# Two-layer transformer trunk with differential, gated linear and memory attention

A Trainium2 kernel in Tile, and a series of changes to it. Each change is traced through the code, then its result is given.

The kernel runs two layers over 512 tokens of width 1024. Layer 0 has differential attention and layer 1 gated linear attention, each with attention over a 256-row memory and followed by an output projection and a gated convolutional FFN. Weights and activations are split into a high and a low F32R part, and each product of split operands is three matmuls that accumulate in a PSUM bank; the high part is made on ACT, the low part on DVE. TensorE runs in program order, and most of the attention layers' projection work sits in the `Filler` queue, from which `F.fill` releases units by credit and `F.need` up to a mark. Most temporaries share the `xs` tag with 40 slots, weight pieces rotate through `raw`, `whi` and `wlo`, and tracked tile accesses order the engines and release the slots.

## The inputs

The reference program's inputs, by name, type and shape:

~~~text
x: float32 [1, 512, 1024]
mem: float32 [1, 256, 1024]
rel_bias: float32 [32, 6]
attn_norm: float32 [2, 1024]
ffn_norm: float32 [2, 1024]
mem_norm: float32 [2, 1024]
w_in_diff: float32 [1, 1024, 2560]
diff_qk_norm: float32 [1, 2, 64]
diff_lambda: float32 [1, 4, 64]
diff_out_norm: float32 [1, 128]
w_in_gla: float32 [1, 1024, 2576]
gla_gate_w: float32 [1, 16, 384]
gla_gate_b: float32 [1, 384]
gla_out_norm: float32 [1, 192]
w_mem_kv: float32 [2, 1024, 512]
mem_qk_norm: float32 [2, 2, 64]
w_out: float32 [2, 1024, 1024]
w_up: float32 [2, 1024, 5632]
conv_w: float32 [2, 3, 5632]
conv_b: float32 [2, 5632]
w_down: float32 [2, 2816, 1024]
~~~

## The kernel

This version passes the check below.

~~~python
import math
from collections import deque
from contextlib import ExitStack
import concourse.bass as bass
import concourse.tile as tile
from concourse import mybir
from concourse._compat import with_exitstack
F32 = mybir.dt.float32
F32R = mybir.dt.float32r
I32 = mybir.dt.int32
AF = mybir.ActivationFunctionType
ALU = mybir.AluOpType
AX = mybir.AxisListType
PSUM = bass.MemoryType.PSUM
DRAM = bass.MemoryType.DRAM
D = 1024
S = 512
KT = D // 128
NB = S // 128
MEM = 256
DFF = 2816
NJ = 2 * DFF // 128
EPS = 1e-6
LAM_INIT = 0.8 - 0.6 * math.exp(-0.3 * 0)
WTILE = 1024
HALVES = (6, 5)
XS = 40
WB = 5
FA, FB = 3.0, 1.2
class Filler:
    def __init__(self):
        self.q = deque()
        self.credit = 0.0
    def add(self, cost, fn):
        self.q.append((cost, fn))
    def mark(self, name):
        self.q.append((0.0, name))
    def _pop(self):
        cost, fn = self.q.popleft()
        if isinstance(fn, str):
            return fn
        fn()
        self.credit -= cost
        return None
    def fill(self, us):
        self.credit = min(self.credit, 0.0) + us
        while self.q and (self.credit > 0 or isinstance(self.q[0][1], str)):
            self._pop()
    def need(self, name):
        if any(fn == name for _, fn in self.q):
            while self._pop() != name:
                pass
    def flush(self):
        while self.q:
            self._pop()
        self.credit = 0.0
@with_exitstack
def trunk(ctx, tc, x, mem, rel_bias, attn_norm, ffn_norm, mem_norm, w_in_diff, diff_qk_norm,
          diff_lambda, diff_out_norm, w_in_gla, gla_gate_w, gla_gate_b, gla_out_norm, w_mem_kv,
          mem_qk_norm, w_out, w_up, conv_w, conv_b, w_down, consts, onehot, out):
    nc = tc.nc
    mm = nc.tensor.matmul
    V, A, G = nc.vector, nc.scalar, nc.gpsimd
    perm = ctx.enter_context(tc.tile_pool(name="perm", bufs=1))
    xs = ctx.enter_context(tc.tile_pool(name="xs", bufs=1))
    wp = ctx.enter_context(tc.tile_pool(name="wp", bufs=2))
    cp = ctx.enter_context(tc.tile_pool(name="cp", bufs=4))
    ps = ctx.enter_context(tc.tile_pool(name="ps", bufs=2, space=PSUM))
    dr = ctx.enter_context(tc.tile_pool(name="dr", bufs=1, space=DRAM))
    ctx.enter_context(tc.manual_schedule(engines={mybir.EngineType.PE}))
    def bank(tag):
        return ps.tile([128, 512], F32, name=f"ps_{tag}", tag=tag)
    def xtile():
        return xs.tile([128, S], F32, name="xt", tag="xs", bufs=XS)
    def split_tiles(pool=None, tag="xs", bufs=XS):
        pool = pool or xs
        return (pool.tile([128, S], F32R, name=tag + "h", tag=tag, bufs=bufs),
                pool.tile([128, S], F32R, name=tag + "l", tag=tag, bufs=bufs))
    def small(name, bufs=None):
        return cp.tile([128, 16], F32, name=name, tag=name, bufs=bufs)
    def blk(b, w=128):
        return slice(w * b, w * b + w)
    C = perm.tile([128, 768], F32, name="C")
    ident, U, BEU = C[:, 0:128], C[:, 128:256], C[:, 256:384]
    MP, MF = C[:, 384:512].bitcast(I32), C[:, 512:640].bitcast(I32)
    ones = C[:, 640:768]
    A.dma_start(ident, consts[:, 0:128])
    eps = perm.tile([128, 1], F32, name="eps")
    V.memset(eps, EPS)
    def transpose(dst, src):
        n = src.shape[0]
        nc.tensor.transpose(dst, src, ident[:n, :n])
    def tables(name):
        tc.keep_in_program_order(A.preload_act_table_set(name))
    def newton(v, y, t):
        V.tensor_mul(t, y, y)
        V.scalar_tensor_tensor(t, t, -0.5, v, op0=ALU.mult, op1=ALU.mult)
        V.scalar_tensor_tensor(y, t, 1.5, y, op0=ALU.add, op1=ALU.mult)
    def rsqrt(src, n, inv, on_dve=False, y=None):
        v, t = small("rs_v")[:, :n], small("rs_t")[:, :n]
        y = small("rs_y")[:, :n] if y is None else y
        V.tensor_scalar(v, src, inv, EPS, op0=ALU.mult, op1=ALU.add)
        if on_dve:
            V.tensor_scalar(t.bitcast(I32), v.bitcast(I32), 1, None, op0=ALU.logical_shift_right)
            V.tensor_scalar(y.bitcast(I32), t.bitcast(I32), -1.0, 1597463007.0, op0=ALU.mult, op1=ALU.add)
            newton(v, y, t)
            newton(v, y, t)
        else:
            A.activation(y, src, AF.Ln, scale=inv, bias=eps)
            A.activation(y, y, AF.Exp, scale=-0.5)
        newton(v, y, t)
        return y
    plan, made = [], []
    K8 = tuple(range(KT))
    PASS = ((0, 1), (2, 3), (6, 7), (4, 5)), ((0, 1, 2, 6, 7), (3, 4, 5))
    def piece(key, src, ks, *ranges):
        plan.append((key, src, ks, ranges))
    for l in range(2):
        if l == 0:
            w = w_in_diff[0]
            piece(("qk", 0), w, K8, (0, 256), (768, 1024))
            piece(("vm", 0), w, K8, (1536, 1792), (2304, 2560))
            piece(("qk", 1), w, K8, (256, 512), (1024, 1280))
            piece(("kv", 0), w_mem_kv[0], K8, (0, 512))
            piece(("v", 1), w, K8, (1792, 2304))
            piece(("qk", 2), w, K8, (512, 768), (1280, 1536))
            piece(("kv", 1), w_mem_kv[1], K8, (0, 512))
        else:
            w = w_in_gla[0]
            piece(("gm", 1), w, K8, (2304, 2576))
            for c in range(5):
                piece(("g", c), w, K8, (512 * c, min(512 * c + 512, 2304)))
        for i, ks in enumerate(PASS[l]):
            for c in range(4):
                piece(("o", l, i, c), w_out[l], ks, (256 * c, 256 * c + 256))
        base = 0
        for nq in HALVES:
            for q in range(base, base + nq):
                piece(("ua", l, q), w_up[l], K8, (256 * q, 256 * q + 256))
                piece(("ug", l, q), w_up[l], K8, (DFF + 256 * q, DFF + 256 * q + 256))
            for c in range(4):
                piece(("dn", l, base, c), w_down[l], tuple(range(2 * base, 2 * base + 2 * nq)),
                      (256 * c, 256 * c + 256))
            base += nq
    def make_piece(hook=None):
        key, src, ks, ranges = plan[len(made)]
        src = src.rearrange("(k p) n -> p k n", p=128)
        w = sum(b - a for a, b in ranges)
        step = WTILE // w
        parts = []
        for i in range(0, len(ks), step):
            kk = ks[i:i + step]
            n = len(kk)
            raw, = (wp.tile([128, WTILE], F32, name="raw", tag="raw", bufs=3)[:, :n * w].rearrange(
                "p (k n) -> p k n", k=n),)
            hi, lo = (wp.tile([128, WTILE], F32R, name=t, tag=t, bufs=WB)[:, :n * w].rearrange(
                "p (k n) -> p k n", k=n) for t in ("whi", "wlo"))
            if hook is not None:
                hook(i // step)
            at = 0
            for c0, c1 in ranges:
                j = 0
                while j < n:
                    e = j + 1
                    while e < n and kk[e] == kk[e - 1] + 1:
                        e += 1
                    nc.sync.dma_start(raw[:, j:e, at:at + c1 - c0], src[:, kk[j]:kk[j] + e - j, c0:c1])
                    j = e
                at += c1 - c0
            A.copy(hi, raw)
            V.tensor_sub(lo, raw, hi.bitcast(F32))
            parts += [(hi[:, j], lo[:, j]) for j in range(n)]
        made.append(parts)
    used = [0]
    def weights(key):
        i = used[0]
        assert plan[i][0] == key, (plan[i][0], key)
        while len(made) < min(i + 2, len(plan)):
            make_piece()
        used[0] += 1
        parts, made[i] = made[i], None
        return parts
    def split(hi, lo, src, gain):
        A.activation(hi, src, AF.Copy, scale=gain)
        V.scalar_tensor_tensor(lo, src, gain, hi.bitcast(F32), op0=ALU.mult, op1=ALU.subtract)
    F = Filler()
    def gemm(sh, sl, nb, key, w, evac, hook=None):
        got, open_ = [], {}
        def unit(b, k0, k1):
            if not got:
                got.extend(weights(key))
            if k0 == 0:
                open_[b] = bank("mm")[:, :w]
            p = open_[b]
            for k in range(k0, k1):
                hi, lo = got[k]
                mm(p, sh[k][:, blk(b)], hi, start=k == 0, stop=False)
                mm(p, sh[k][:, blk(b)], lo, start=False, stop=False)
                mm(p, sl[k][:, blk(b)], hi, start=False, stop=k == KT - 1)
            if k1 == KT:
                if hook is not None and b == 0:
                    hook()
                evac(b, open_.pop(b))
        for b in range(nb):
            for k in range(0, KT, 2):
                F.add(6 * w / 2370.0, lambda b=b, k=k: unit(b, k, k + 2))
    def product(p, parts, n, pairs, ids=None):
        for i in range(len(parts)) if ids is None else ids:
            (hi, lo), (bh, bl) = parts[i], pairs[i]
            mm(p, hi[:, blk(n)], bh, start=i == 0, stop=False)
            mm(p, hi[:, blk(n)], bl, start=False, stop=False)
            mm(p, lo[:, blk(n)], bh, start=False, stop=i == len(parts) - 1)
    xT = [None] * KT
    xh, xl = [None] * KT, [None] * KT
    xres = dr.tile([KT, 128, S], F32, name="xres")
    bias_d = dr.tile([6, 128, 640], F32, name="bias_d")
    cols_a = perm.tile([128, 32], F32, name="cols_a")
    cols = perm.tile([128, 32], F32, name="cols")
    cv = [perm.tile([128, 4, NJ], F32, name=f"cv{l}") for l in range(2)]
    gw = perm.tile([17, 384], F32, name="gw")
    nlam = perm.tile([128, 1], F32, name="nlam")
    kmT = [perm.tile([128, 2, MEM], F32, name=f"kmT{l}") for l in range(2)]
    vm = [perm.tile([128, 2, MEM], F32, name=f"vm{l}") for l in range(2)]
    r_x = perm.tile([128, 3, 4], F32, name="r_x")
    r_mem = perm.tile([128, 2], F32, name="r_mem")
    def col(i, t=cols):
        return t[:, i:i + 1]
    c_attn = lambda l, k: col(8 * l + k, cols_a)
    c_mem = lambda l, k: col(16 + 8 * l + k, cols_a)
    c_ffn = lambda l, k: col(8 * l + k)
    c_dq, c_dk = col(16), col(17)
    c_mq = lambda l: col(18 + 2 * l)
    c_mk = lambda l: col(19 + 2 * l)
    c_do = col(22)
    c_go = lambda t: col(23 + t)
    def group_norm(pool, y, nb, ng, d, on_dve=False):
        ss = small("ss")
        for b in range(0, nb, 2):
            sq = xtile()[:, :2 * ng * d]
            A.activation(sq, y[:, b:b + 2].rearrange("p b n -> p (b n)"), AF.Square)
            V.reduce_sum(ss[:, b * ng:(b + 2) * ng], sq.rearrange("p (g d) -> p g d", d=d), axis=AX.X)
        r = rsqrt(ss[:, :nb * ng], nb * ng, 1.0 / d, on_dve)
        yv = y.rearrange("p b (g d) -> p (b g) d", d=d)
        V.tensor_mul(yv, yv, r.unsqueeze(2).to_broadcast([128, nb * ng, d]))
    def bias_and_lambda(ip):
        rb = ip.tile([32,6],F32,name='rb')
        lv, lp = ip.tile([128,256],F32,name='lv'), ip.tile([128,128],F32,name='lp').rearrange("p (a b) -> p a b", a=2)
        l2 = small("l2")[:, :2]
        nc.sync.dma_start(rb, rel_bias)
        parts = []
        for c in (slice(0, 512), slice(512, 640)):
            n = c.stop - c.start
            oh = ip.tile([32,n],F32,name=f'oh{n}')
            nc.sync.dma_start(oh, onehot[:, c])
            parts.append((c, n, oh))
        nc.sync.dma_start(lv, diff_lambda[0].rearrange("a b -> (a b)").partition_broadcast(128))
        def run(ip):
            for c, n, oh in parts:
                p = bank("lg")
                mm(p[:6, :n], rb, oh, start=True, stop=True)
                bs = ip.tile([6,n],F32,name=f'bs{n}')
                V.tensor_copy(bs, p[:6, :n])
                nc.sync.dma_start(bias_d[:, :, c], bs.unsqueeze(1).to_broadcast([6, 128, n]))
            lv4 = lv.rearrange("p (a c b) -> p a c b", a=2, c=2)
            V.tensor_mul(lp, lv4[:, :, 0], lv4[:, :, 1])
            V.reduce_sum(l2, lp, axis=AX.X)
            A.activation(l2, l2, AF.Exp)
            V.scalar_tensor_tensor(nlam, l2[:, 1:2], -LAM_INIT, l2[:, 0:1], op0=ALU.add, op1=ALU.subtract)
        return run
    tables("natural_log_exp_and_others")
    memT = [xtile() for _ in range(4)]
    first = [bank("mm"), bank("mm"), bank("sm"), bank("sm")]
    with tc.tile_pool(name="ini", bufs=1) as ip:
        rows_a = ip.tile([32, 128], F32, name="rows_a")
        rows = ip.tile([26, 128], F32, name="rows")
        mt = ip.tile([128, 2, D], F32, name="mt")
        xt = [ip.tile([128, NB, 256], F32, name=f"xt{j}") for j in range(4)]
        junk = ip.tile([128, D], F32, name="junk")
        nc.sync.dma_start(rows_a[0:16], attn_norm.rearrange("l (k p) -> (l k) p", p=128))
        nc.sync.dma_start(rows_a[16:32], mem_norm.rearrange("l (k p) -> (l k) p", p=128))
        def load_tokens(j):
            nc.sync.dma_start(xt[j], x[0].rearrange("(b p) n -> p b n", p=128)[:, :, blk(j, 256)])
        make_piece(load_tokens)
        for b in range(2):
            nc.sync.dma_start(mt[:, b], mem[0, blk(b)])
        A.dma_start(C[:, 128:768], consts[:, 128:768])
        run = bias_and_lambda(ip)
        G.dma_start(rows[0:16], ffn_norm.rearrange("l (k p) -> (l k) p", p=128))
        for c in range(2):
            G.dma_start(rows[16:18, blk(c, 64)], diff_qk_norm[0])
            G.dma_start(rows[18:22, blk(c, 64)], mem_qk_norm.rearrange("l j d -> (l j) d"))
        G.dma_start(rows[22:23], diff_out_norm)
        G.dma_start(rows[23:24], gla_out_norm[:, 0:128])
        G.dma_start(rows[24:25, 0:64], gla_out_norm[:, 128:192])
        G.dma_start(rows[24:25, 64:128], gla_out_norm[:, 0:64])
        G.dma_start(rows[25:26], gla_out_norm[:, 64:192])
        G.dma_start(gw[0:16], gla_gate_w[0])
        G.dma_start(gw[16:17], gla_gate_b)
        p = bank("lg")
        transpose(p[:, :32], rows_a)
        V.tensor_copy(cols_a, p[:, :32])
        def features(k):
            p = bank("tp")
            for b in range(NB):
                transpose(p[:, blk(b)], xt[k // 2][:, b, blk(k % 2)])
            xh[k], xl[k] = split_tiles()
            split(xh[k], xl[k], p, c_attn(0, k))
            xT[k] = xtile()
            A.copy(xT[k], p)
            nc.sync.dma_start(xres[k], xT[k])
        def mem_features(i):
            p = bank("lg")
            for j in range(2):
                for b in range(2):
                    transpose(p[:, 256 * j + 128 * b:256 * j + 128 * b + 128], mt[:, b, blk(2 * i + j)])
            A.copy(memT[i], p)
        sq4, ssx, ssm = small("ss4"), small("ss"), small("ss")
        features(0)
        parts = weights(("qk", 0))
        for k in range(KT):
            if k + 1 < KT:
                features(k + 1)
            if k >= 4:
                mem_features(k - 4)
            if k == 5:
                run(ip)
            hi, lo = parts[k]
            for b in range(NB):
                mm(first[b], xh[k][:, blk(b)], hi, start=k == 0, stop=False)
                mm(first[b], xh[k][:, blk(b)], lo, start=False, stop=False)
                mm(first[b], xl[k][:, blk(b)], hi, start=False, stop=k == KT - 1)
            if k % 2:
                j = k // 2
                A.activation(junk, xt[j].rearrange("p b n -> p (b n)"), AF.Square)
                V.reduce_sum(sq4[:, 4 * j:4 * j + 4], junk.rearrange("p (b n) -> p b n", b=NB), axis=AX.X)
        V.reduce_sum(ssx[:, :NB], sq4.rearrange("p (j b) -> p b j", b=NB), axis=AX.X)
        rsqrt(ssx[:, :NB], NB, 1.0 / D, y=r_x[:, 0])
        for b in range(2):
            A.activation(junk, mt[:, b], AF.Square, accum_out=ssm[:, b:b + 1])
        rsqrt(ssm[:, :2], 2, 1.0 / D, y=r_mem)
        p = bank("lg")
        transpose(p[:, :26], rows)
        V.tensor_copy(cols[:, :26], p[:, :26])
        for c in (c_dq, c_mq(0), c_mq(1)):
            V.tensor_scalar_mul(c, c, 0.125)
        V.tensor_scalar_mul(c_do, c_do, 1.0 - LAM_INIT)
        for t in range(3):
            V.tensor_scalar_mul(c_go(t), c_go(t), 0.5)
    def mem_kv(l):
        hs, ls = [None] * KT, [None] * KT
        km = [None]
        def operands():
            km[0] = xtile().rearrange("p (b n) -> p b n", b=2)
            for k in range(KT):
                if k % 2 == 0:
                    mh, ml = split_tiles()
                c = blk(k % 2, 256)
                hs[k], ls[k] = mh[:, c], ml[:, c]
                split(hs[k], ls[k], memT[k // 2][:, c], c_mem(l, k))
        def ev(b, p):
            A.activation(km[0][:, b], p[:, :256], AF.Copy, scale=r_mem[:, b:b + 1])
            A.activation(vm[l][:, b], p[:, 256:], AF.Copy, scale=r_mem[:, b:b + 1])
        def keys():
            F.need(f"kv{l}")
            p = bank("lg")
            for hp in range(2):
                for b in range(2):
                    transpose(p[:, 256 * hp + 128 * b:256 * hp + 128 * b + 128], km[0][:, b, blk(hp)])
            A.activation(kmT[l].rearrange("p a b -> p (a b)"), p, AF.Copy, scale=c_mk(l))
        gemm(hs, ls, 2, ("kv", l), 512, ev)
        F.add(0.0, lambda: group_norm(None, km[0], 2, 4, 64))
        F.mark(f"kv{l}")
        return operands, keys
    def conv_rows(pool, l):
        cw = conv_w[l].rearrange("t (j p) -> (t j) p", p=128)
        cr = [pool.tile([88, 128], F32, name="cr", bufs=4) for _ in range(2)]
        nc.sync.dma_start(cr[0], cw[0:88])
        nc.sync.dma_start(cr[1][0:44], cw[88:132])
        nc.sync.dma_start(cr[1][44:88], conv_b[l].rearrange("(j p) -> j p", p=128))
        return cr
    def conv_columns(cr, l):
        p = bank("tp")
        for q in range(2):
            transpose(p[:, blk(q, 88)], cr[q])
        V.tensor_copy(cv[l].rearrange("p a b -> p (a b)"), p[:, :176])
    class MemAttn:
        def __init__(self, pool, l, qm, mix, on_dve):
            self.pool, self.l, self.qm, self.mix, self.on_dve = pool, l, qm, mix, on_dve
            self.live = {}
        def norm(self):
            group_norm(self.pool, self.qm, NB, 4, 64, self.on_dve)
        def queries(self):
            self.qT = [xtile() for _ in range(2)]
            for hp in range(2):
                p = bank("tp")
                for b in range(NB):
                    transpose(p[:, blk(b)], self.qm[:, b, blk(hp)])
                A.activation(self.qT[hp], p, AF.Copy, scale=c_mq(self.l))
        def logits(self, u):
            b, j = divmod(u, 2)
            if j == 0:
                self.sm = small("smm")
            pl = bank("lg")
            hh = blk(j, 64)
            for hp in range(2):
                mm(pl[:, blk(hp, 256)], self.qT[hp][hh, blk(b)], kmT[self.l][hh, hp], start=True, stop=True)
            nm = small("nmm")
            V.tensor_reduce(nm[:, :2], pl.rearrange("p (a b) -> p a b", a=2), axis=AX.X, op=ALU.max, negate=True)
            pe = xtile()
            for hp in range(2):
                A.activation(pe[:, blk(hp, 256)], pl[:, blk(hp, 256)], AF.Exp, bias=nm[:, hp:hp + 1],
                             accum_out=self.sm[:, 2 * hp + j:2 * hp + j + 1])
            self.live[u] = pe, self.sm
        def turn(self, u):
            pe, sm = self.live[u]
            pt = bank("tp")
            for t in range(4):
                transpose(pt[:, blk(t)], pe[:, blk(t)])
            pT = xtile()
            V.tensor_copy(pT, pt)
            self.live[u] = pT, sm
        def values(self, u):
            b, j = divmod(u, 2)
            pT, sm = self.live.pop(u)
            if j == 0:
                self.po = bank("sm")
            po = self.po
            for hp in range(2):
                h = 2 * hp + j
                for kb in range(2):
                    mm(po[:, blk(h, 64)], pT[:, blk(2 * hp + kb)], vm[self.l][:, kb, blk(h, 64)],
                       start=kb == 0, stop=kb == 1)
            if j:
                rc = small("rcm")
                V.reciprocal(rc[:, :4], sm[:, :4])
                V.tensor_mul(self.qm[:, b].rearrange("p (h d) -> p h d", d=64),
                             po[:, :256].rearrange("p (h d) -> p h d", d=64),
                             rc[:, :4].unsqueeze(2).to_broadcast([128, 4, 64]))
        def finish(self):
            for hp in range(2):
                p = bank("tp")
                for b in range(NB):
                    transpose(p[:, blk(b)], self.qm[:, b, blk(hp)])
                mh, ml = split_tiles()
                split(mh, ml, p, 1.0)
                self.mix[6 + hp] = (mh, ml)
        def slot(self, t):
            if 0 <= t - 2 < 8:
                self.values(t - 2)
            if 0 <= t < 8:
                self.logits(t)
            if 0 <= t - 1 < 8:
                self.turn(t - 1)
            if t == 11:
                self.finish()
    def diff_layer(pool, mix):
        r = r_x[:, 0]
        qm = pool.tile([128, NB, MEM], F32, name="qm", bufs=1)
        v0 = pool.tile([128, NB, 256], F32, name="v0", bufs=1)
        v12 = pool.tile([128, NB, 512], F32, name="v12", bufs=1)
        vs = [v0, v12[:, :, 0:256], v12[:, :, 256:512]]
        qk = {}
        def halves(d0, d1):
            def ev(b, p):
                A.activation(d0[:, b], p[:, :256], AF.Copy, scale=r[:, b:b + 1])
                A.activation(d1[:, b], p[:, 256:], AF.Copy, scale=r[:, b:b + 1])
            return ev
        def project_qk(pr):
            qk[pr] = (pool.tile([128, NB, 256], F32, name="qs", bufs=1),
                      pool.tile([128, NB, 256], F32, name="ks", bufs=1))
            gemm(xh, xl, NB, ("qk", pr), 512, halves(*qk[pr]))
            F.mark(f"qk{pr}")
        heads = {}
        def norms(pr, i):
            F.need(f"qk{pr}")
            group_norm(pool, qk[pr][i], NB, 4, 64)
        def prepare(h):
            pr, j = divmod(h, 2)
            t2 = []
            for src, g, nm in zip(qk[pr], (c_dq, c_dk), ("qT", "kT")):
                dst = pool.tile([128, S], F32, name=nm, bufs=3)
                p = bank("tp")
                for b in range(NB):
                    transpose(p[:, blk(b)], src[:, b, blk(j)])
                A.activation(dst, p, AF.Copy, scale=g)
                t2.append(dst)
            sm = cp.tile([128, 16], F32, name="smd", tag="smd")
            heads[h] = dict(q=t2[0], k=t2[1], s2=sm.rearrange("p (m b) -> p m b", b=8),
                            nm=small("nmd"), rc=small("rcd"), v=vs[pr], j=j)
        live = {}
        def logits(u):
            h, i = divmod(u, 4)
            H = heads[h]
            nk = 128 * (i + 1)
            s2, nm, rc = H["s2"], H["nm"], H["rc"]
            if i == 0:
                bt = H["bt"] = pool.tile([128, S], F32, name="bt", bufs=2)
                src = bass.AP(tensor=bias_d.tensor, offset=bias_d[h].offset + 127, ap=[[639, 128], [1, 512]])
                nc.sync.dma_start(bt, src)
                G.memset(bt[0:64, 448:512], -1e30)
            e = []
            for m in range(2):
                hh = blk(m, 64)
                pl = bank("lg")
                mm(pl[:, :nk], H["q"][hh, blk(i)], H["k"][hh, :nk], start=True, stop=True)
                em = xtile()
                n1 = nm[:, 2 * i + m:2 * i + m + 1]
                V.tensor_tensor_reduce(
                    out=em[:, :nk], in0=pl[:, :nk], in1=H["bt"][:, 384 - 128 * i:512], scale=-1.0,
                    scalar=1e38, op0=ALU.add, op1=ALU.min, accum_out=n1)
                A.activation(em[:, :nk], em[:, :nk], AF.Exp, scale=-1.0, bias=n1,
                             accum_out=s2[:, m, i:i + 1])
                e.append(em)
            V.reciprocal(rc[:, 2 * i:2 * i + 1], s2[:, 1, i:i + 1])
            V.tensor_scalar(rc[:, 2 * i + 1:2 * i + 2], rc[:, 2 * i:2 * i + 1],
                            s2[:, 0, i:i + 1], nlam, op0=ALU.mult, op1=ALU.mult)
            V.scalar_tensor_tensor(e[1][:, :nk], e[1][:, :nk], rc[:, 2 * i + 1:2 * i + 2],
                                   e[0][:, :nk], op0=ALU.mult, op1=ALU.add)
            live[u] = e[1]
        def turn(u):
            i = u % 4
            nk = 128 * (i + 1)
            pt = bank("tp")
            for kb in range(i + 1):
                transpose(pt[:, blk(kb)], live[u][:, blk(kb)])
            wT = xtile()
            A.copy(wT[:, :nk], pt[:, :nk])
            live[u] = wT
        def values(u):
            h, i = divmod(u, 4)
            H = heads[h]
            if i == 0:
                F.need(f"v{h // 2}")
                H["po"] = bank("sm")
            po, wT = H["po"], live.pop(u)
            for kb in range(i + 1):
                mm(po[:, blk(i)], wT[:, blk(kb)], H["v"][:, kb, blk(H["j"])], start=kb == 0, stop=kb == i)
            if i == 3:
                rs = small("rs0")
                V.reciprocal(rs[:, :NB], H["s2"][:, 0, :NB])
                o = H["o"] = pool.tile([128, NB, 128], F32, name="o", bufs=2)
                V.tensor_mul(o, po.rearrange("p (b d) -> p b d", d=128),
                             rs[:, :NB].unsqueeze(2).to_broadcast([128, NB, 128]))
                group_norm(pool, o, NB, 1, 128)
        def finish(h):
            p = bank("tp")
            for b in range(NB):
                transpose(p[:, blk(b)], heads[h]["o"][:, b])
            mh, ml = split_tiles()
            split(mh, ml, p, c_do)
            mix[h] = (mh, ml)
        qk[0] = (pool.tile([128, NB, 256], F32, name="qs", bufs=1),
                 pool.tile([128, NB, 256], F32, name="ks", bufs=1))
        ev = halves(*qk[0])
        for b in range(NB):
            ev(b, first[b])
        norms(0, 0)
        norms(0, 1)
        gemm(xh, xl, NB, ("vm", 0), 512, halves(v0, qm))
        F.mark("v0")
        F.fill(10.0)
        prepare(0)
        F.fill(1.2)
        prepare(1)
        ma = MemAttn(pool, 0, qm, mix, False)
        M0 = 12
        for t in range(28):
            if t == 0:
                project_qk(1)
                ops0, keys0 = mem_kv(0)
                gemm(xh, xl, NB, ("v", 1), 512, lambda b, p: A.activation(
                    v12[:, b], p, AF.Copy, scale=r[:, b:b + 1]))
                F.mark("v1")
                project_qk(2)
                ops1, keys1 = mem_kv(1)
            if t == 8:
                ma.norm()
            if t == 9:
                keys0()
            if t == 2:
                ops0()
            if t == 11:
                ops1()
            if t == 22:
                keys1()
            if t == 8:
                crs = [conv_rows(pool, l) for l in range(2)]
            if t in (18, 22):
                conv_columns(crs[t // 4 - 4], t // 4 - 4)
            if t == 14:
                load_x()
                out_proj(0, mix, 0, None)
            if t in (20, 24):
                out_proj(0, mix, t // 4 - 4, None)
            f = FA if t < 14 else FB
            if t == 11:
                ma.queries()
            if t < 24:
                logits(t)
            if 0 <= t - 2 < 24:
                values(t - 2)
            F.fill(f)
            if t in (5, 6, 13, 14):
                norms((t + 3) // 8, (t + 3) % 8)
            if 0 <= t - 1 < 24:
                turn(t - 1)
            ma.slot(t - M0)
            F.fill(f)
            if t in (7, 8, 15, 16):
                prepare(2 * (t // 7) + (t + 1) % 8)
            if t % 4 == 3 and t >= 7:
                finish(t // 4 - 1)
        F.flush()
    def gla_layer(pool, mix, acc):
        r = r_x[:, 2]
        qm = pool.tile([128, NB, MEM], F32, name="qm", bufs=1)
        q = pool.tile([128, NB, 384], F32, name="q", bufs=1)
        k = pool.tile([128, NB, 384], F32, name="k", bufs=1)
        v = pool.tile([128, NB, 768], F32, name="gv", bufs=1)
        rr = pool.tile([128, NB, 768], F32, name="rr", bufs=1)
        la = pool.tile([128, NB, 384], F32, name="la", bufs=1)
        gl = pool.tile([128, NB, 16], F32, name="gl", bufs=1)
        glT = xtile()[:17]
        rq, rh = small("rq"), small("rh")
        def scales():
            token_rsqrt(acc, 2, True)
            V.tensor_scalar_mul(rq[:, :NB], r, 96.0 ** -0.5)
            V.tensor_scalar_mul(rh[:, :NB], r, 0.5)
        def copy(dst, src, b, sc=r):
            A.activation(dst, src, AF.Copy, scale=sc[:, b:b + 1])
        def ev_gl(b, p):
            copy(gl[:, b], p[:, :16], b)
            copy(qm[:, b], p[:, 16:], b)
        def ev_r(b, p, off, w):
            th = xtile()[:, :w]
            d = rr[:, b, off:off + w]
            A.activation(th, p, AF.Tanh, scale=rh[:, b:b + 1])
            copy(d, p, b)
            V.scalar_tensor_tensor(d, th, 1.0, d, op0=ALU.add, op1=ALU.mult)
        def ev0(b, p):
            copy(q[:, b], p[:, :384], b, rq)
            copy(k[:, b, :128], p[:, 384:], b)
        def ev1(b, p):
            copy(k[:, b, 128:], p[:, :256], b)
            copy(v[:, b, :256], p[:, 256:], b)
        gemm(xh, xl, NB, ("gm", 1), 272, ev_gl, scales)
        F.flush()
        gemm(xh, xl, NB, ("g", 0), 512, ev0)
        gemm(xh, xl, NB, ("g", 1), 512, ev1)
        F.mark("qk")
        gemm(xh, xl, NB, ("g", 2), 512, lambda b, p: copy(v[:, b, 256:], p, b))
        F.mark("v")
        gemm(xh, xl, NB, ("g", 3), 512, lambda b, p: ev_r(b, p, 0, 512))
        F.mark("r0")
        gemm(xh, xl, NB, ("g", 4), 256, lambda b, p: ev_r(b, p, 512, 256))
        F.mark("r1")
        ma = MemAttn(pool, 1, qm, mix, True)
        G.memset(glT, 1.0)
        F.fill(1.0)
        p = bank("tp")
        for b in range(NB):
            transpose(p[:16, blk(b)], gl[:, b])
        V.tensor_copy(glT[:16], p[:16])
        ma.norm()
        F.fill(2.0)
        for b in range(NB):
            pz = bank("lg")
            mm(pz[:, :384], glT[:, blk(b)], gw, start=True, stop=True)
            t = xtile()[:, :384]
            A.activation(t, pz[:, :384], AF.Abs)
            A.activation(t, t, AF.Exp, scale=-1.0)
            A.activation(t, t, AF.Ln, bias=1.0)
            V.scalar_tensor_tensor(la[:, b], pz[:, :384], 0.0, t, op0=ALU.min, op1=ALU.subtract)
            F.fill(1.5)
        tables("exp_and_others")
        ma.queries()
        F.fill(2.0)
        for t in range(12):
            ma.slot(t)
            F.fill(2.4)
        two = [[xtile()[:96] for _ in range(2)] for _ in range(2)]
        ie, ed, qi, ke, ki = (xtile()[:96] for _ in range(5))
        s = xtile()
        kd, o_ = {}, {}
        def decays(h):
            eg = two[0][h % 2]
            hs = blk(h, 96)
            pg, pd = bank("lg"), bank("lg")
            for b in range(NB):
                mm(pg[:96, blk(b)], la[:, b, hs], U, start=True, stop=True)
                mm(pd[:96, blk(b)], la[:, b, hs], BEU, start=True, stop=True)
            A.activation(eg, pg[:96], AF.Exp, scale=1.0 / 16)
            A.activation(ie, pg[:96], AF.Exp, scale=-1.0 / 16)
            A.activation(ed, pd[:96], AF.Exp, scale=1.0 / 16)
        def products(h):
            eg, qe = two[0][h % 2], two[1][h % 2]
            hs = blk(h, 96)
            pq, pk = bank("tp"), bank("tp")
            for b in range(NB):
                transpose(pq[:96, blk(b)], q[:, b, hs])
            for b in range(NB):
                transpose(pk[:96, blk(b)], k[:, b, hs])
            V.tensor_mul(qe, pq[:96], eg)
            V.tensor_mul(ki, pk[:96], ie)
            V.tensor_mul(qi, pq[:96], ie)
            V.tensor_mul(ke, pk[:96], eg)
            V.tensor_mul(ed, pk[:96], ed)
        def scores(h):
            qe = two[1][h % 2]
            G.memset(s, 0.0)
            sv = s.rearrange("p (b n) -> p b n", b=NB)
            for a_, b_, M in ((ki, qe, MP), (ke, qi, MF)):
                pp = bank("lg")
                for b in range(NB):
                    mm(pp[:, blk(b)], a_[:, blk(b)], b_[:, blk(b)], start=True, stop=True)
                V.copy_predicated(sv, M.unsqueeze(1).to_broadcast([128, NB, 128]),
                                  pp.rearrange("p (b n) -> p b n", b=NB))
        def turn_keys(h):
            pt = bank("tp")
            for b in range(NB):
                transpose(pt[:, blk(b, 96)], ed[:, blk(b)])
            kd[h] = pool.tile([128, NB, 96], F32, name="kd", bufs=1)
            A.copy(kd[h].rearrange("p b d -> p (b d)"), pt[:, :384])
        state = {}
        def states(h, b2):
            eg = two[0][h % 2]
            if h:
                F.need("v")
            pkv = bank("lg"), bank("lg")
            for c in range(2):
                for b in (2 * b2, 2 * b2 + 1):
                    if 2 * b + c < 7:
                        mm(pkv[c][:96, blk(b % 2, 192)], kd[h][blk(c, 64), b], v[blk(c, 64), b, blk(h, 192)],
                           start=True, stop=True)
            for n in range(4 * b2, min(4 * b2 + 4, 7)):
                b, c = divmod(n, 2)
                sl = pkv[c][:96, blk(b % 2, 192)]
                sn = pool.tile([96, 192], F32, name="st", bufs=4)
                if n == 0:
                    V.tensor_copy(sn, sl)
                else:
                    V.scalar_tensor_tensor(sn, state[n - 1], eg[:, 64 * n + 63:64 * n + 64], sl,
                                           op0=ALU.mult, op1=ALU.add)
                state[n] = sn
        def outputs(h, b2):
            qe = two[1][h % 2]
            hv = blk(h, 192)
            if b2 == 0:
                o_[h] = pool.tile([128, NB, 192], F32, name="go", bufs=2)
            po = bank("sm")
            for b in (2 * b2, 2 * b2 + 1):
                oc = blk(b % 2, 192)
                if b:
                    mm(po[:, oc], s[:, blk(b)], v[:, b, hv], start=True, stop=False)
                else:
                    for c in range(2):
                        mm(po[blk(c, 64), oc], s[:, blk(c, 64)], v[:, b, hv], start=True, stop=c == 0)
                for c in range(2):
                    n = 2 * b + c
                    if n:
                        mm(po[blk(c, 64), oc], qe[:, blk(n, 64)], state[n - 1], start=False, stop=True)
            A.copy(o_[h][:, 2 * b2:2 * b2 + 2].rearrange("p b d -> p (b d)"), po[:, :384])
        def gate(pair):
            F.need(f"r{pair}")
            for h in (2 * pair, 2 * pair + 1):
                V.tensor_mul(rr[:, :, blk(h, 192)], rr[:, :, blk(h, 192)], o_[h])
        def finish(pair):
            for t in range(3 * pair, 3 * pair + 3):
                p = bank("tp")
                for b in range(NB):
                    transpose(p[:, blk(b)], rr[:, b, blk(t)])
                mh, ml = split_tiles()
                split(mh, ml, p, c_go(t % 3))
                mix[t] = (mh, ml)
        f = 2.5
        decays(0)
        F.need("qk")
        F.fill(f)
        products(0)
        F.fill(f)
        for h in range(4):
            scores(h)
            F.fill(f)
            turn_keys(h)
            if h < 3:
                decays(h + 1)
            F.fill(f)
            states(h, 0)
            F.fill(f)
            if h == 2:
                gate(0)
            outputs(h, 0)
            states(h, 1)
            if h < 3:
                products(h + 1)
            F.fill(f)
            outputs(h, 1)
            group_norm(pool, o_[h], NB, 1, 192, True)
            F.fill(f)
            if h == 2:
                finish(0)
                load_x()
                out_proj(1, mix, 0, None)
        gate(1)
        F.fill(22.0)
        finish(1)
        F.flush()
    def load_x():
        for k in range(KT):
            xT[k] = xtile()
            nc.sync.dma_start(xT[k], xres[k])
    def update(n, p, gain, acc):
        V.tensor_add(xT[n], xT[n], p)
        if gain is None:
            return
        xh[n], xl[n] = split_tiles()
        split(xh[n], xl[n], xT[n], gain(n))
        sq = xtile()
        A.activation(sq, xT[n], AF.Square)
        if acc[0] is not None:
            (V if n == KT - 1 else G).tensor_add(sq, sq, acc[0])
        acc[0] = sq
    def token_rsqrt(acc, i, on_dve):
        p = bank("sm")
        for b in range(NB):
            mm(p[:, b:b + 1], acc[0][:, blk(b)], ones[:, 0:1], start=True, stop=True)
        return rsqrt(p[:, :NB], NB, 1.0 / D, on_dve, y=r_x[:, i])
    def out_proj(l, mix, part, acc):
        ks = PASS[l][part]
        got = {}
        def unit(c, n, i):
            if i == 0:
                if n == 0:
                    got[c] = weights(("o", l, part, c))
                got["p"] = bank("mm")
            p = got["p"]
            product(p, got[c], n, [mix[k] for k in ks], (i,))
            if i == len(ks) - 1:
                update(2 * c + n, p, None if acc is None else (lambda k: c_ffn(l, k)), acc)
        for c in range(4):
            for n in range(2):
                for i in range(len(ks)):
                    F.add(0.65, lambda c=c, n=n, i=i: unit(c, n, i))
    def ffn(pool, l, acc):
        rB = pool.tile([128, S], F32, name="rB", bufs=1)
        us = [pool.tile([128, S + 2], F32, name=f"u{i}", bufs=1) for i in range(4)]
        for u in us:
            G.memset(u[:, 0:2], 0.0)
        nu = [0]
        def up(parts, n):
            i = nu[0]
            nu[0] += 1
            p = bank("mm" if i % 4 < 2 else "sm")
            product(p, parts, n, list(zip(xh, xl)))
            return p, us[i % 4]
        def conv(p, u, j):
            V.tensor_mul(u[:, 2:], p, rB)
            c = pool.tile([128, S], F32, name="cvo", bufs=6)
            A.activation(c, u[:, 2:], AF.Identity, scale=cv[l][:, 2, j:j + 1], bias=cv[l][:, 3, j:j + 1])
            V.scalar_tensor_tensor(c, u[:, 1:S + 1], cv[l][:, 1, j:j + 1], c, op0=ALU.mult, op1=ALU.add)
            V.scalar_tensor_tensor(c, u[:, 0:S], cv[l][:, 0, j:j + 1], c, op0=ALU.mult, op1=ALU.add)
            return c
        def row_scales(r):
            p = bank("sm")
            for b in range(NB):
                dg = pool.tile([128, 128], F32, name="dg", bufs=2)
                V.tensor_scalar_mul(dg, ident, r[:, b:b + 1])
                mm(p[:, blk(b)], ones, dg, start=True, stop=True)
            A.copy(rB, p)
        base = 0
        for half, nq in enumerate(HALVES):
            mids = []
            for q in range(base, base + nq):
                wa = weights(("ua", l, q))
                wg = None
                for n in range(2):
                    ua = up(wa, n)
                    wg = wg or weights(("ug", l, q))
                    if q == 0 and n == 0:
                        r = token_rsqrt(acc, 1, False)
                    ug = up(wg, n)
                    if q == 0 and n == 0:
                        row_scales(r)
                    ca = conv(*ua, 2 * q + n)
                    cg = conv(*ug, 22 + 2 * q + n)
                    A.activation(cg, cg, AF.Silu)
                    V.tensor_mul(ca, ca, cg)
                    mh, ml = split_tiles() if len(mids) < 7 else split_tiles(pool, "mid", 14)
                    A.copy(mh, ca)
                    V.tensor_sub(ml, ca, mh.bitcast(F32))
                    mids.append((mh, ml))
            last = half == 1
            if last and l == 0:
                tables("natural_log_exp_and_others")
            acc2 = [None]
            todo = []
            def to_out(c):
                for n in range(2):
                    ot = xtile()
                    p = bank("mm" if n == 0 else "sm")
                    for b in range(NB):
                        transpose(p[:, blk(b)], xT[2 * c + n][:, blk(b)])
                    if n:
                        A.copy(ot, p)
                    else:
                        V.tensor_copy(ot, p)
                    nc.sync.dma_start(out[0, :, blk(2 * c + n)].rearrange("(b p) n -> p b n", p=128),
                                      ot.rearrange("p (b n) -> p b n", b=NB))
            for c in range(4):
                pn = bank("lg"), bank("tp")
                parts = weights(("dn", l, base, c))
                for n in range(2):
                    product(pn[n], parts, n, mids)
                    if n == 0 and todo:
                        to_out(todo.pop())
                for n in range(2):
                    update(2 * c + n, pn[n], (lambda k: c_attn(1, k)) if last and l == 0 else None, acc2)
                    if last and l == 0:
                        nc.sync.dma_start(xres[2 * c + n], xT[2 * c + n])
                if last and l == 1:
                    todo.append(c)
            if todo:
                to_out(todo.pop())
            base += nq
        return acc2
    acc = None
    for l in range(2):
        with tc.tile_pool(name=f"at{l}", bufs=2) as pool:
            mix = [None] * 8
            if l == 0:
                diff_layer(pool, mix)
            else:
                gla_layer(pool, mix, acc)
            acc = [None]
            out_proj(l, mix, len(PASS[l]) - 1, acc)
            F.flush()
        with tc.tile_pool(name=f"ff{l}", bufs=2) as pool:
            acc = ffn(pool, l, acc)
_INS = ["x", "mem", "rel_bias", "attn_norm", "ffn_norm", "mem_norm", "w_in_diff", "diff_qk_norm",
        "diff_lambda", "diff_out_norm", "w_in_gla", "gla_gate_w", "gla_gate_b", "gla_out_norm",
        "w_mem_kv", "mem_qk_norm", "w_out", "w_up", "conv_w", "conv_b", "w_down"]
def _constants():
    import numpy as np
    i = np.arange(128)
    same = (i[:, None] // 64) == (i[None, :] // 64)
    le = i[:, None] <= i[None, :]
    c = np.zeros((128, 768), np.float32)
    c[:, 0:128] = np.eye(128)
    c[:, 128:256] = same & le
    c[:, 256:384] = same & ~le
    c[:, 384:512] = same & le
    c[:, 512:640] = same & ~le
    c[:, 640:768] = 1.0
    rel = np.arange(640) - 511
    n = np.abs(rel)
    large = 8 + sum((n >= t).astype(np.int64) for t in (12, 16, 23, 32, 46, 64, 91))
    bucket = np.where(n < 8, n, large) + np.where(rel > 0, 16, 0)
    onehot = (np.arange(32)[:, None] == bucket[None, :]).astype(np.float32)
    return c, onehot
def kernel(**inputs):
    import numpy as np
    import concourse.bacc as _bacc
    import concourse.tile as _tile
    from concourse.bass_utils import run_bass_kernel_spmd as _run
    nc = _bacc.Bacc("TRN2", target_bir_lowering=False, num_devices=1)
    arrays, args = {}, []
    c, onehot = _constants()
    named = [(n, inputs[n]) for n in _INS] + [("consts", c), ("onehot", onehot)]
    for name, a in named:
        a = np.ascontiguousarray(a)
        arrays[f"in_{name}_dram"] = a
        args.append(nc.dram_tensor(f"in_{name}_dram", a.shape, mybir.dt.from_np(a.dtype),
                                   kind="ExternalInput").ap())
    args.append(nc.dram_tensor("out_0_dram", (1, S, D), F32, kind="ExternalOutput").ap())
    with _tile.TileContext(nc) as tc:
        trunk(tc, *args)
    r = _run(nc, [arrays], core_ids=[0])
    return r.results[0]["out_0_dram"]
~~~

## The check

Each version is built for the chip and then run in the instruction-level simulator with its race detector on. The run must end, and the outputs must be finite and agree with the reference within bounds. A version can fail by a data race (a PSUM bank conflict among them), a semaphore race, a deadlock, NaN or inf, wrong values, a read of memory that it has not written, or a refusal by the build. The simulator fills memory that was never written with NaN and refuses most reads of bytes that still belong to an earlier tile. Tile gives a tile its slot at its first write; tiles of one tag take their slots in the order in which the code first writes them, while other ready work may be reordered; a deadlock over slots is found when the kernel is built.

## Change 1, to the kernel above

~~~diff
--- before.py
+++ after.py
@@ -26,7 +26,6 @@
 HALVES = (6, 5)
 XS = 40
 WB = 5
-FA, FB = 3.0, 1.2
 class Filler:
     def __init__(self):
         self.q = deque()
@@ -181,8 +180,9 @@
         parts, made[i] = made[i], None
         return parts
     def split(hi, lo, src, gain):
-        A.activation(hi, src, AF.Copy, scale=gain)
+        i = A.activation(hi, src, AF.Copy, scale=gain)
         V.scalar_tensor_tensor(lo, src, gain, hi.bitcast(F32), op0=ALU.mult, op1=ALU.subtract)
+        return i
     F = Filler()
     def gemm(sh, sl, nb, key, w, evac, hook=None):
         got, open_ = [], {}
@@ -242,23 +242,23 @@
         r = rsqrt(ss[:, :nb * ng], nb * ng, 1.0 / d, on_dve)
         yv = y.rearrange("p b (g d) -> p (b g) d", d=d)
         V.tensor_mul(yv, yv, r.unsqueeze(2).to_broadcast([128, nb * ng, d]))
-    def bias_and_lambda(ip):
-        rb = ip.tile([32,6],F32,name='rb')
-        lv, lp = ip.tile([128,256],F32,name='lv'), ip.tile([128,128],F32,name='lp').rearrange("p (a b) -> p a b", a=2)
+    def bias_and_lambda():
+        rb = xtile()[:32, :6]
+        lv, lp = xtile()[:, :256], xtile()[:, :128].rearrange("p (a b) -> p a b", a=2)
         l2 = small("l2")[:, :2]
         nc.sync.dma_start(rb, rel_bias)
         parts = []
         for c in (slice(0, 512), slice(512, 640)):
             n = c.stop - c.start
-            oh = ip.tile([32,n],F32,name=f'oh{n}')
+            oh = xtile()[:32, :n]
             nc.sync.dma_start(oh, onehot[:, c])
             parts.append((c, n, oh))
         nc.sync.dma_start(lv, diff_lambda[0].rearrange("a b -> (a b)").partition_broadcast(128))
-        def run(ip):
+        def run():
             for c, n, oh in parts:
                 p = bank("lg")
                 mm(p[:6, :n], rb, oh, start=True, stop=True)
-                bs = ip.tile([6,n],F32,name=f'bs{n}')
+                bs = xtile()[:6, :n]
                 V.tensor_copy(bs, p[:6, :n])
                 nc.sync.dma_start(bias_d[:, :, c], bs.unsqueeze(1).to_broadcast([6, 128, n]))
             lv4 = lv.rearrange("p (a c b) -> p a c b", a=2, c=2)
@@ -284,7 +284,7 @@
         for b in range(2):
             nc.sync.dma_start(mt[:, b], mem[0, blk(b)])
         A.dma_start(C[:, 128:768], consts[:, 128:768])
-        run = bias_and_lambda(ip)
+        run = bias_and_lambda()
         G.dma_start(rows[0:16], ffn_norm.rearrange("l (k p) -> (l k) p", p=128))
         for c in range(2):
             G.dma_start(rows[16:18, blk(c, 64)], diff_qk_norm[0])
@@ -304,7 +304,7 @@
             for b in range(NB):
                 transpose(p[:, blk(b)], xt[k // 2][:, b, blk(k % 2)])
             xh[k], xl[k] = split_tiles()
-            split(xh[k], xl[k], p, c_attn(0, k))
+            tc.keep_in_program_order(split(xh[k], xl[k], p, c_attn(0, k)))
             xT[k] = xtile()
             A.copy(xT[k], p)
             nc.sync.dma_start(xres[k], xT[k])
@@ -323,7 +323,7 @@
             if k >= 4:
                 mem_features(k - 4)
             if k == 5:
-                run(ip)
+                run()
             hi, lo = parts[k]
             for b in range(NB):
                 mm(first[b], xh[k][:, blk(b)], hi, start=k == 0, stop=False)
@@ -331,7 +331,7 @@
                 mm(first[b], xl[k][:, blk(b)], hi, start=False, stop=k == KT - 1)
             if k % 2:
                 j = k // 2
-                A.activation(junk, xt[j].rearrange("p b n -> p (b n)"), AF.Square)
+                tc.keep_in_program_order(A.activation(junk, xt[j].rearrange("p b n -> p (b n)"), AF.Square))
                 V.reduce_sum(sq4[:, 4 * j:4 * j + 4], junk.rearrange("p (b n) -> p b n", b=NB), axis=AX.X)
         V.reduce_sum(ssx[:, :NB], sq4.rearrange("p (j b) -> p b j", b=NB), axis=AX.X)
         rsqrt(ssx[:, :NB], NB, 1.0 / D, y=r_x[:, 0])
@@ -585,29 +585,30 @@
                 keys1()
             if t == 8:
                 crs = [conv_rows(pool, l) for l in range(2)]
-            if t in (18, 22):
-                conv_columns(crs[t // 4 - 4], t // 4 - 4)
+            if t in (15, 16):
+                conv_columns(crs[t - 15], t - 15)
             if t == 14:
                 load_x()
                 out_proj(0, mix, 0, None)
             if t in (20, 24):
                 out_proj(0, mix, t // 4 - 4, None)
-            f = FA if t < 14 else FB
+            f = 2.8 if t < 14 else 1.3
+            if t in (7, 15):
+                prepare(t // 4 + 1)
+                prepare(t // 4 + 2)
             if t == 11:
                 ma.queries()
             if t < 24:
                 logits(t)
+            if t in (5, 6, 13, 14):
+                norms((t + 3) // 8, (t + 3) % 8)
             if 0 <= t - 2 < 24:
                 values(t - 2)
             F.fill(f)
-            if t in (5, 6, 13, 14):
-                norms((t + 3) // 8, (t + 3) % 8)
             if 0 <= t - 1 < 24:
                 turn(t - 1)
             ma.slot(t - M0)
             F.fill(f)
-            if t in (7, 8, 15, 16):
-                prepare(2 * (t // 7) + (t + 1) % 8)
             if t % 4 == 3 and t >= 7:
                 finish(t // 4 - 1)
         F.flush()
~~~

It moves the `bias_and_lambda` temporaries into the `xs` pool, pins the prologue's ACT splits and squares in program order, and reschedules `norms`, `prepare`, `conv_columns` and fill amounts in `diff_layer`. Two things are to be checked: whether every `xs` tile in the prologue can get a slot under the pinned ACT order, and whether the paired `prepare` calls find free `qT` and `kT` slots.

The prologue takes from the `xs` tag 4 `memT` tiles, 5 temporaries of `bias_and_lambda`, 3 tiles in each of 8 `features(k)` and 2 `bs`: 35 against `XS = 40`. At step 7 `prepare(2)` and `prepare(3)` take the third `qT` slot and that of head 0, last read by `logits(3)`; at step 15 only head 3 still needs its tiles. Both places hold.

The `whi` tag has `WB = 5` slots. `("qk", 0)` is 512 wide, so `step = WTILE // w` is 2 and its 8 slices fill 4 slots. After `features(0)`, `weights(("qk", 0))` also makes `("vm", 0)`, 4 more parts. Its first `A.copy(hi, raw)` takes slot 5; its second needs a slot of `("qk", 0)`.

The earliest of those is freed by the matmuls of `k` = 1, which read `xh[1]`. The ACT half of `split` in `features(1)` writes `xh[1]`, and `tc.keep_in_program_order` holds it behind the four copies. The copy waits for the slot, the slot for the matmul, the matmul for the split, and the split for the copy: a closed circle.

Verdict: it deadlocks.

Result: the version deadlocked.

~~~text
DeadlockException: Deadlock detected!
Tile whi_197 (needed by I-201, InstTensorCopy from kernel.py::169) is waiting for a slot of tag 'whi' (without tag= or offset=, a tile's tag is its name) of pool 'wp' (bufs=5); all of that tag's slots are held by whi_115, whi_123, whi_131, whi_139, whi_190.
Tile raw_523 (needed by I-526, InstDMACopy from kernel.py::166) is waiting for a slot of tag 'raw' (without tag= or offset=, a tile's tag is its name) of pool 'wp' (bufs=3); all of that tag's slots are held by raw_196, raw_203, raw_210.
If the tiles on a line above must be live at the same time, raise bufs= for their tag or give some of them another tag.
  line 976, in kernel: with _tile.TileContext(nc) as tc:
~~~

## Change 2, to the kernel above

~~~diff
--- before.py
+++ after.py
@@ -26,7 +26,7 @@
 HALVES = (6, 5)
 XS = 40
 WB = 5
-FA, FB = 3.0, 1.2
+FA, FB = 2.8, 1.3
 class Filler:
     def __init__(self):
         self.q = deque()
@@ -585,14 +585,17 @@
                 keys1()
             if t == 8:
                 crs = [conv_rows(pool, l) for l in range(2)]
-            if t in (18, 22):
-                conv_columns(crs[t // 4 - 4], t // 4 - 4)
+            if t in (15, 16):
+                conv_columns(crs[t - 15], t - 15)
             if t == 14:
                 load_x()
                 out_proj(0, mix, 0, None)
             if t in (20, 24):
                 out_proj(0, mix, t // 4 - 4, None)
-            f = FA if t < 14 else FB
+            f = 2.8 if t < 14 else 1.3
+            if t in (7, 15):
+                prepare(t // 4 + 1)
+                prepare(t // 4 + 2)
             if t == 11:
                 ma.queries()
             if t < 24:
~~~

It adds paired `prepare` calls before `logits` at steps 7 and 15 beside the existing later calls, moves `conv_columns` to steps 15 and 16, and changes the fill amounts. Two things are to be checked: whether repeated `prepare` calls always find free slots among three `qT` and `kT` buffers, and whether `qs` and `ks` stay intact until the last `prepare` that reads them.

The calls now run in the order `prepare(2)`, `prepare(3)`, `logits(7)`, `prepare(2)` in step 7 and `prepare(3)` at the end of step 8. At the first pair only head 1 still needs its `qT` and `kT`; head 0 was last read by `logits(3)`, so two of three slots are free. The repeated calls replace `heads[2]` before `logits(8)` and `heads[3]` before `logits(12)`. The first copies are never read and have no later accessor, so each repeat finds a slot. Heads 4 and 5 go the same way: at step 15 only head 3 is live, and the repeats end before `logits(16)` and `logits(20)`.

`qs` and `ks` have `bufs=1`. A 512-wide unit costs 1.296; 11.2 of fill before the loop and 5.6 per step give 48 units by the end of step 8, where pair 1 is read last. Pair 2's first `evac` is in unit 60, after 16 + 16 + 8 + 16 + 3 others. `norms` ran once, at steps 5 and 6, so both copies are equal. No later tile follows pair 2. `crs` is loaded from step 8, before `conv_columns`.

Verdict: it passes the check.

Result: the version passed the check.

## Change 3, on top of change 2

~~~diff
--- before.py
+++ after.py
@@ -26,7 +26,6 @@
 HALVES = (6, 5)
 XS = 40
 WB = 5
-FA, FB = 2.8, 1.3
 class Filler:
     def __init__(self):
         self.q = deque()
@@ -242,19 +241,19 @@
         r = rsqrt(ss[:, :nb * ng], nb * ng, 1.0 / d, on_dve)
         yv = y.rearrange("p b (g d) -> p (b g) d", d=d)
         V.tensor_mul(yv, yv, r.unsqueeze(2).to_broadcast([128, nb * ng, d]))
-    def bias_and_lambda(ip):
-        rb = ip.tile([32,6],F32,name='rb')
-        lv, lp = ip.tile([128,256],F32,name='lv'), ip.tile([128,128],F32,name='lp').rearrange("p (a b) -> p a b", a=2)
+    def bias_and_lambda():
+        rb = xtile()[:32, :6]
+        lv, lp = xtile()[:, :256], xtile()[:, :128].rearrange("p (a b) -> p a b", a=2)
         l2 = small("l2")[:, :2]
         nc.sync.dma_start(rb, rel_bias)
         parts = []
         for c in (slice(0, 512), slice(512, 640)):
             n = c.stop - c.start
-            oh = ip.tile([32,n],F32,name=f'oh{n}')
+            oh = xtile()[:32, :n]
             nc.sync.dma_start(oh, onehot[:, c])
             parts.append((c, n, oh))
         nc.sync.dma_start(lv, diff_lambda[0].rearrange("a b -> (a b)").partition_broadcast(128))
-        def run(ip):
+        def run():
             for c, n, oh in parts:
                 p = bank("lg")
                 mm(p[:6, :n], rb, oh, start=True, stop=True)
@@ -284,7 +283,7 @@
         for b in range(2):
             nc.sync.dma_start(mt[:, b], mem[0, blk(b)])
         A.dma_start(C[:, 128:768], consts[:, 128:768])
-        run = bias_and_lambda(ip)
+        run = bias_and_lambda()
         G.dma_start(rows[0:16], ffn_norm.rearrange("l (k p) -> (l k) p", p=128))
         for c in range(2):
             G.dma_start(rows[16:18, blk(c, 64)], diff_qk_norm[0])
@@ -323,7 +322,7 @@
             if k >= 4:
                 mem_features(k - 4)
             if k == 5:
-                run(ip)
+                run()
             hi, lo = parts[k]
             for b in range(NB):
                 mm(first[b], xh[k][:, blk(b)], hi, start=k == 0, stop=False)
@@ -600,17 +599,15 @@
                 ma.queries()
             if t < 24:
                 logits(t)
+            if t in (5, 6, 13, 14):
+                norms((t + 3) // 8, (t + 3) % 8)
             if 0 <= t - 2 < 24:
                 values(t - 2)
             F.fill(f)
-            if t in (5, 6, 13, 14):
-                norms((t + 3) // 8, (t + 3) % 8)
             if 0 <= t - 1 < 24:
                 turn(t - 1)
             ma.slot(t - M0)
             F.fill(f)
-            if t in (7, 8, 15, 16):
-                prepare(2 * (t // 7) + (t + 1) % 8)
             if t % 4 == 3 and t >= 7:
                 finish(t // 4 - 1)
         F.flush()
~~~

It drops the later `prepare` calls, moves `norms` ahead of `values`, removes the `ip` parameters, and places most `bias_and_lambda` temporaries in `xs`, while `bs` still comes from `ip`. Two things are to be checked: whether `ip` inside `run` resolves to a pool still open at the call, and whether `qs` and `ks` are complete and normalised before each paired `prepare`.

`trunk` binds `ip` in `with tc.tile_pool(name="ini", bufs=1) as ip:`. Without the parameter, `ip` in `bs = ip.tile([6,n],F32,name=f'bs{n}')` is a free variable that Python looks up when `run()` executes. That call stands under `if k == 5:` inside the `with` block, so the pool is open, and `bs512` and `bs128` have a slot each. The five temporaries moved to `xs`, with 4 `memT` and 24 feature tiles, take 33 of 40 slots.

A unit costs 1.296, and the credit is 11.2 before the loop plus 5.6 per step. Step 5 reaches `norms(1, 0)` with 31 units popped; `F.need("qk1")` pops unit 32, pair 1's last. `ks` is normalised at step 6, and `prepare(2)` and `prepare(3)` follow at step 7. That step starts at 39 units, and pair 2 first writes `qs` in unit 60, so the single slots still hold pair 1.

At step 13, 65 units are popped and `F.need("qk2")` pops up to 72. Both tiles are normalised by step 14, before `prepare(4)` and `prepare(5)` at step 15.

Verdict: it passes the check.

Result: the version passed the check.

## Change 4, on top of change 3

~~~diff
--- before.py
+++ after.py
@@ -257,7 +257,7 @@
             for c, n, oh in parts:
                 p = bank("lg")
                 mm(p[:6, :n], rb, oh, start=True, stop=True)
-                bs = ip.tile([6,n],F32,name=f'bs{n}')
+                bs = xtile()[:6, :n]
                 V.tensor_copy(bs, p[:6, :n])
                 nc.sync.dma_start(bias_d[:, :, c], bs.unsqueeze(1).to_broadcast([6, 128, n]))
             lv4 = lv.rearrange("p (a c b) -> p a c b", a=2, c=2)
~~~

It allocates `bs`, the staging tile for the bias rows written to `bias_d`, from the `xs` pool through `xtile()` instead of from `ip`. Two things are to be checked: whether the `xs` tag has a slot for each `bs` when `run` first writes it, and whether each `bs` slot stays held until its DMA into `bias_d` has read it.

`run()` stands at `k == 5`, after `features(6)` and `mem_features(1)`. The `xs` tiles first written before it are `rb`, two `oh`, `lv`, 21 from `features(0)` to `features(6)` and 2 `memT`: 27. The two `bs` are tiles 28 and 29; `lp`, `features(7)` and two more `memT` bring the prologue to 35. With `XS = 40`, each `bs` has a slot even if nothing is released. A tile is `[128, S]`, so `[:6, :n]` with `n` of 512 or 128 fits.

`V.tensor_copy(bs, p[:6, :n])` writes all six rows that the DMA into `bias_d` reads, and that tracked read waits for the copy. A slot's release depends on every accessor of its tile, the DMA included, so no later tile gets the bytes before the transfer has finished. The second `bs` comes from its own `xtile()` call and leaves the first alone. `to_broadcast([6, 128, n])` repeats the source, which the Trainium skill's page "DMA: Bandwidth & Descriptors" allows, and the two column ranges of `bias_d` are disjoint.

Verdict: it passes the check.

Result: the version passed the check.

## Change 5, to the kernel above

~~~diff
--- before.py
+++ after.py
@@ -26,7 +26,7 @@
 HALVES = (6, 5)
 XS = 40
 WB = 5
-FA, FB = 3.0, 1.2
+FA, FB = 2.8, 1.3
 class Filler:
     def __init__(self):
         self.q = deque()
~~~

It lowers `FA` from 3.0 to 2.8 and raises `FB` from 1.2 to 1.3, changing how much queued work the `F.fill(f)` calls in `diff_layer` release. Two things are to be checked: whether evacuations of `project_qk(2)` first write `qs` and `ks` only after `prepare(3)` is issued, and whether `xs` tiles held by queued work leave slots for `load_x` and later tiles.

`FA` and `FB` are read only in `f = FA if t < 14 else FB`, so two fills give 5.6 per step below 14. A 512-wide unit costs `6 * w / 2370.0`, 1.296. Units queue as 16 for `("vm", 0)`, 16 for pair 1, 8 for `("kv", 0)`, 16 for `("v", 1)`, then pair 2, whose first `evac` is in unit 60. With 11.2 filled before the loop, the credit is 61.6 at the end of step 8, which is 48 units, and `prepare(3)` is issued there. `F.need("v1")` at step 10 reaches 56, and unit 60 runs in step 11. The single `qs` and `ks` slots change owner after their last read.

At step 13 `norms(2, 0)` calls `F.need("qk2")`, which runs up to unit 72 and ends all reads of the 16 `xh` and `xl` tiles. At `load_x()` in step 14 the live `xs` tiles are 8 operands of `("kv", 1)`, 2 memory `qT`, 2 in each attention pipeline and 4 in `mix`: 18, then 26. The operands last until unit 80 in step 18; step 17 holds at most 32 of 40.

Verdict: it passes the check.

Result: the version passed the check.

## Change 6, on top of change 3

~~~diff
--- before.py
+++ after.py
@@ -257,7 +257,7 @@
             for c, n, oh in parts:
                 p = bank("lg")
                 mm(p[:6, :n], rb, oh, start=True, stop=True)
-                bs = ip.tile([6,n],F32,name=f'bs{n}')
+                bs = xtile()[:6, :n]
                 V.tensor_copy(bs, p[:6, :n])
                 nc.sync.dma_start(bias_d[:, :, c], bs.unsqueeze(1).to_broadcast([6, 128, n]))
             lv4 = lv.rearrange("p (a c b) -> p a c b", a=2, c=2)
@@ -599,8 +599,6 @@
                 ma.queries()
             if t < 24:
                 logits(t)
-            if t in (5, 6, 13, 14):
-                norms((t + 3) // 8, (t + 3) % 8)
             if 0 <= t - 2 < 24:
                 values(t - 2)
             F.fill(f)
~~~

It allocates `bs` from the `xs` pool through `xtile()` and removes the `norms` calls at steps 5, 6, 13 and 14 of the `diff_layer` loop. Two things are to be checked: whether `xs` has a slot for each `bs` until its DMA to `bias_d` completes, and whether `qs` and `ks` of pairs 1 and 2 are complete and normalised when `prepare` reads them.

The two `bs` tiles bring the prologue's `xs` tiles to 4 `memT`, 5 temporaries, 24 feature tiles and 2, which is 35 of 40. The DMA into `bias_d` is an accessor of `bs`, so the slot stays held until it has read. That place holds.

`norms(pr, i)` does two things: `F.need` and an in-place `group_norm`. The calls left are `norms(0, 0)` and `norms(0, 1)`. Completeness survives by credit: step 7 starts with 39 units, past pair 1's last, 32; step 15 starts with 11.2 + 14 × 5.6 + 2 × 1.3 = 92.2, which at 1.296 a unit is 72, pair 2's last.

Normalisation does not survive. `halves` scales `qs` and `ks` only by the token factor `r[:, b:b + 1]`; the reciprocal root mean square of each 64-column group is never applied to pairs 1 and 2. `prepare(2)` to `prepare(5)` transpose those raw values, and `logits` takes a softmax of their products plus the bias, which is not scale-free. `group_norm` on `o` comes after the softmax and cannot undo it. `mix[2]` to `mix[5]` carry finite, wrong heads into `out_proj`.

Verdict: it gives wrong values.

Result: the version gave wrong values.

~~~text
output 0 (1, 512, 1024): relative error 9.045e-02 (under 2e-2 is asked for); farthest at (0, 75, 755): 5.9303998947143555 for -3.8983654975891113
~~~
